# A change to a kernel

A Trainium2 kernel in raw Bass. Each change is traced through the code before it is run; then its result is given, and at the end why.

## The inputs

From the reference program:

~~~python
D_MODEL = 1024
BATCH = 1
SEQ = 512
DEPTH = 1
DEC_BATCH = 1
DEC_SEQ = 32
PAST_LEN = 128
CHUNK = 64
QBLOCK = 128
EPS = 1e-6
NEG_INF = -1e30
A_HEADS = 8
A_HEAD_DIM = 64
A_WIDTH = A_HEADS * A_HEAD_DIM
DECAY_LORA = 64
AAA_LORA = 64
GATE_LORA = 160
A_COLS = 3 * A_WIDTH + DECAY_LORA + AAA_LORA + GATE_LORA
GN_EPS = 64e-5
SPLIT_A = (A_WIDTH, 2 * A_WIDTH, 3 * A_WIDTH, 3 * A_WIDTH + DECAY_LORA,
           3 * A_WIDTH + DECAY_LORA + AAA_LORA)
B_HEADS = 4
B_HEAD_DIM = 64
B_VDIM = 2 * B_HEAD_DIM
B_QK_WIDTH = B_HEADS * 2 * B_HEAD_DIM
B_V_WIDTH = B_HEADS * B_VDIM
B_COLS = 2 * B_QK_WIDTH + B_V_WIDTH
GATE_COLS = 2 * D_MODEL
N_IN = A_COLS + B_COLS + GATE_COLS
SPLIT_IN = (A_COLS, A_COLS + B_QK_WIDTH, A_COLS + 2 * B_QK_WIDTH, A_COLS + B_COLS)
D_FF = ((8 * D_MODEL + 3 * 256 - 1) // (3 * 256)) * 256
kernel_name = 'rwkv7_diffattn_gated_streaming_encoder'
~~~

The reference program's inputs, by name, type and shape:

~~~text
x_prompt: float32 [1, 512, 1024]
x_sample: float32 [1, 32, 1024]
cache_k: float32 [1, 1, 128, 4, 2, 64]
cache_v: float32 [1, 1, 128, 4, 128]
state_wkv: float32 [1, 1, 8, 64, 64]
state_shift: float32 [1, 1, 1, 1824]
norm_mix_pre: float32 [1, 1024]
norm_mix_post: float32 [1, 1024]
norm_ffn_pre: float32 [1, 1024]
norm_ffn_post: float32 [1, 1024]
w_in: float32 [1, 1024, 5408]
b_gate: float32 [1, 2048]
rwkv_mu: float32 [1, 1824]
rwkv_w0: float32 [1, 512]
rwkv_w2: float32 [1, 64, 512]
rwkv_a0: float32 [1, 512]
rwkv_a2: float32 [1, 64, 512]
rwkv_g2: float32 [1, 160, 512]
rwkv_k_k: float32 [1, 512]
rwkv_k_a: float32 [1, 512]
rwkv_r_k: float32 [1, 8, 64]
rwkv_ln_w: float32 [1, 512]
rwkv_ln_b: float32 [1, 512]
diff_lq1: float32 [1, 64]
diff_lk1: float32 [1, 64]
diff_lq2: float32 [1, 64]
diff_lk2: float32 [1, 64]
diff_subln: float32 [1, 128]
w_out_a: float32 [1, 512, 1024]
w_out_b: float32 [1, 512, 1024]
w_o: float32 [1, 1024, 1024]
w_ffn_in: float32 [1, 1024, 5632]
w_ffn_out: float32 [1, 2816, 1024]
~~~

## The kernel

This version passes the check below. Parts that the changes do not touch are left out, as marked.

~~~python
import math
from contextlib import ExitStack
import numpy as np
import concourse.bass as bass
from concourse import mybir
ALU = mybir.AluOpType
ACT = mybir.ActivationFunctionType
AX = mybir.AxisListType
F32 = mybir.dt.float32
F32R = mybir.dt.float32r
P = 128
D = 1024
KT = D // P
SEQ, DEC, PAST = 512, 32, 128
TOK = SEQ + DEC
HALF = TOK // 2
J = TOK + 1
JS = SEQ + 1
CHUNK = 64
NCH = SEQ // CHUNK
EPS = 1e-6
NEG = -1e30
AH, AD = 8, 64
AW = AH * AD
CT = AW // P
GATE_LORA = 160
A_COLS = 3 * AW + 64 + 64 + GATE_LORA
GN_EPS = 64e-5
BH, BD_, BV = 4, 64, 128
BW = BH * BV
N_IN = A_COLS + 3 * BW + 2 * D
D_FF = ((8 * D + 3 * 256 - 1) // (3 * 256)) * 256
FT = D_FF // P
LAM_INIT = 0.8 - 0.6 * math.exp(0.0)
SCALE = BD_ ** -0.5
DECAY = math.exp(-0.5)
LEVELS = [2, 4, 8, 16, 32]
TILES = [(t * P, P) for t in range(SEQ // P)] + [(SEQ, DEC)]
NT = len(TILES)
SAMPLE = NT - 1
NC = 15
CCOL = [min(P * i, A_COLS - P) for i in range(NC)]
CR, CK, CV, CWA, CG, CG2 = 0, 4, 8, 12, 13, 14
G2P = P - 32
PV_SHIFT, PV_MU, PV_W0, PV_A0, PV_KK, PV_KA, PV_RK, PV_LNW, PV_LNB, PV_BG = 0, 15, 30, 34, 38, 42, 46, 50, 54, 58
PV_N = PV_BG + 2 * KT
K_ID, K_SC = 0, P
K_M0 = K_SC + 2 * P
K_LV = K_M0 + P
K_BD = K_LV + len(LEVELS) * 64
K_I64 = K_BD + P
K_SCAN = K_I64 + 64
K_N = K_SCAN + J
# ... lines 54 to 71 left out
DENSE = [("qkv", i) for i in range(12)] + [("c", i) for i in range(NC)]
# ... lines 73 to 76 left out
BLOCK = {d: n for n, d in enumerate(DENSE)}
DOWN_PARTS = [(0, 8), (8, 7), (15, 7)]
UNITS, SEGS = [], []
# ... lines 80 to 91 left out
UNIT_END = {u: max(n for n, s in enumerate(SEGS) if s[0] == u) + 1 for u in range(len(UNITS))}
BLOCK_END = {d: max(n for n, s in enumerate(SEGS) if s[1:] == d) + 1 for d in DENSE}
UNIT_OF = {}
# ... lines 95 to 99 left out
WKV = [(t, g) for t in range(NT) for g in range(2)]
def levels(t):
    return range(len(LEVELS) if t < SAMPLE else len(LEVELS) - 1)
def schedule():
    def dense(kind, i, part=0, parts=1):
        return ("dense", kind, i, part, parts)
    def skew(n, *stages):
        return [(st, i - k) for i in range(n + len(stages) - 1) for k, st in reversed(list(enumerate(stages)))
                if 0 <= i - k < n]
# ... lines 109 to 112 left out
    heads = [(t, h) for t in range(NT) for h in range(BH)]
    s += [("attS", *heads[0]), ("attS", *heads[1])]
    left = 0
    for i, th in enumerate(heads):
        s += pieces[:1] + [("attP", *th)] + pieces[1:2]
        if i + 2 < len(heads):
            s += [("attS", *heads[i + 2])]
        s += pieces[2:3] + [("attO", *th)]
        pieces = pieces[3:]
# ... lines 122 to 129 left out
    for c in range(CT):
        s += [("knorm", c)] + gates[:1]
        gates = gates[1:]
    s += [("krsqrt",)]
    for c in range(CT):
        s += gates[:1] + [("rw1", c)] + gates[1:2] + [("rw2", c)]
        gates = gates[2:]
    s += [("init0",)] + gates
    fill = [dense("outB", i, p, 2) for i in range(8) for p in range(2)]
    for t in range(NT):
        s += [("init",)] if t == SAMPLE else []
        for st in ("tok", "scores", "x0", "gv"):
            s += [("w", st, t, g) for g in range(2)]
        for lv in levels(t):
            for st in ("wm", "wd", "wt"):
                s += [(st, lv, t, g) for g in range(2)]
            s += fill[:1] if lv % 5 else []
            fill = fill[1:] if lv % 5 else fill
        for st in ("wu", "ef", "chain0", "q", "y") + (("chain1",) if t < SAMPLE else ()):
            s += [("w", st, t, g) for g in range(2)]
        if t >= SAMPLE - 1:
            s += [("final", t, g) for g in range(2)]
    assert len(fill) <= 0, len(fill)
    s += [("ymean", c) for c in range(CT)] + [("yvar", c) for c in range(CT)] + [("yfin", c) for c in range(CT)]
    s += [dense("outA", i) for i in range(8)]
    for r, kind in enumerate(("wo", "down")):
        for i in range(8):
            s += [dense(kind, i)] + ([("ztok", r, i - 1)] if i else [])
        s += [("ztok", r, 7)]
        s += skew(NT, "zA0", "zB", "zC") + [("ffn",)] if r == 0 else [("zA1", t) for t in range(NT)]
    return s
SCHEDULE = schedule()
def fills(step):
# ... lines 163 to 179 left out
    if k == "knorm":
        return ["q0", "q1"]
    if k == "rw1":
        return ["w0", "w1", "a0", "a1"]
    if k == "rw2":
        return ["b0", "b1"]
    if k == "init":
        return ["s"]
    if k == "w":
        return {"tok": ["t0", "t1"], "scores": ["b0", "b1", "k0", "k1"], "gv": ["gv"], "x0": ["x"], "wu": ["wu"],
                "ef": ["e0", "e1"] if step[2] < SAMPLE else ["e0"], "chain0": ["c"], "chain1": ["c"],
                "q": ["q"], "y": ["y"]}[step[1]]
    if k in ("wm", "wd", "wt"):
        return [k[1]]
    if k == "final":
        return ["f"]
    if k in ("ymean", "yvar"):
        return ["m0", "m1"]
    if k == "yfin":
        return ["g0", "g1"]
    if k == "ztok":
        return ["z0", "z1"]
    return []
FILL = {}
for _s in SCHEDULE:
    for _f in fills(_s):
        FILL[(_s, _f)] = len(FILL)
def encoder_kernel(nc, i_, o_):
    ctx = ExitStack()
    phase2 = ExitStack()
    region = ExitStack()
    def sb(name, shape, dt=F32, at=ctx):
        return at.enter_context(nc.sbuf_tensor(name, shape, dt))
    def sem(name):
        return ctx.enter_context(nc.semaphore(name))
# ... lines 215 to 233 left out
    C = sb("C", [P, NC, J + 1], at=phase2)
# ... lines 235 to 239 left out
    lt = sb("lt", [P, 2, 4, 2 * P], at=phase2)
    gt = sb("gt", [P, 2, 4, 2 * P], at=phase2)
    X = sb("X", [P, 2, 4, P], at=phase2)
    XT = sb("XT", [P, 2, 4, P], at=phase2)
    ag = sb("ag", [P, 2, 4, 2, 64], at=phase2)
    wu = sb("wu", [P, 2, 4, 2, 64], at=phase2)
# ... lines 246 to 271 left out
    AR = sb("AR", [P, CT, 2, J], at=region)
# ... lines 273 to 277 left out
    tok = sb("tok", [P, 2, 3, 4, 64], at=inner)
    ebd = sb("ebd", [P, 2, 2, 2, P], at=inner)
# ... lines 280 to 293 left out
    S = sb("S", [P, FT, 2, TOK], F32R)
# ... lines 295 to 302 left out
    dps = [ctx.enter_context(nc.psum_tensor(f"dense{i}", [P, 2, 512], F32)) for i in range(2)]
    side = [ctx.enter_context(nc.psum_tensor(f"side{i}", [P, 512], F32)) for i in range(4)]
# ... lines 305 to 309 left out
    filled = sem("filled")
# ... lines 311 to 319 left out
    s_ = {n: sem(n) for n in names.split()}
    x_sems = [sem(f"x_loaded{t}") for t in range(NT)]
    def bank(step, f):
        return side[FILL[(step, f)] % 4]
    def open_bank(pe, step, f):
        n = FILL[(step, f)]
        if n >= 4:
            pe.wait_ge(drained[n % 4], n // 4)
        return side[n % 4]
    def full_bank(eng, step, f):
        n = FILL[(step, f)]
        eng.wait_ge(filled, n + 1)
        return side[n % 4]
    def drain_sem(step, f):
        return drained[FILL[(step, f)] % 4]
    def landed(eng, step, f):
        n = FILL[(step, f)]
        eng.wait_ge(drained[n % 4], n // 4 + 1)
    def block_full(eng, d):
        eng.wait_ge(seg_done, BLOCK_END[d])
        return dps[BLOCK[d] % 2]
    def block_sem(d):
        return dense_read[BLOCK[d] % 2]
    def block_landed(eng, d):
        eng.wait_ge(dense_read[BLOCK[d] % 2], BLOCK[d] // 2 + 1)
    class Chain:
        def __init__(self, eng, s):
            self.eng, self.s, self.count = eng, s, {}
        def __call__(self, ins):
            self.mark(ins, self.s, "")
        def mark(self, ins, s, name):
            self.count[name] = self.count.get(name, 0) + 1
            ins.then_inc(s, 1)
            self.eng.wait_ge(s, self.count[name])
    def x_rows(t):
        return i_["x_prompt"][0, t * P:(t + 1) * P, :] if t < SAMPLE else i_["x_sample"][0, :, :]
    def y_rows(t):
        return o_["y_prompt"][0, t * P:(t + 1) * P, :] if t < SAMPLE else o_["y_sample"][0, :, :]
# ... lines 358 to 364 left out
    block = ctx.enter_context(nc.Block())
    def st_count(t, ch, g):
        return 4 * t + 2 * ch + g + 1
    def key_tiles(t):
        return [(kt * P, P) for kt in range(t + 1)] if t < SAMPLE else [(0, PAST), (PAST, DEC)]
    def chunks(t):
        return [(c, CHUNK) for c in range(2)] if t < SAMPLE else [(0, DEC)]
    def first(t):
        return TILES[t][0] if t < SAMPLE else JS
    N_SMALL, N_ATT = 16, 7
    @block.sync
    def _(sp):
# ... lines 377 to 380 left out
        for u, (kind, n, part) in enumerate(UNITS):
# ... lines 382 to 394 left out
            if kind in ("qkv", "gA", "gB", "c"):
                c0 = CCOL[n] if kind == "c" else COL0[kind] + n * P
                sp.dma_start(dst.rearrange("p (k n) -> p k n", k=KT), w_in[:, :, c0:c0 + P]).then_inc(raw_loaded[slot], 16)
            elif kind in ("outA", "outB"):
                w = w_oa if kind == "outA" else w_ob
                sp.dma_start(dst.rearrange("p (k n) -> p k n", k=CT), w[:, :, n * 256:(n + 1) * 256]).then_inc(
                    raw_loaded[slot], 16)
            elif kind == "wo":
                sp.dma_start(dst.rearrange("p (k n) -> p k n", k=KT), w_o[:, :, n * P:(n + 1) * P]).then_inc(
                    raw_loaded[slot], 16)
            else:
                k0, kn = DOWN_PARTS[part]
                sp.dma_start(dst[:, 0:kn * P].rearrange("p (k n) -> p k n", k=kn),
                             w_fo[:, k0:k0 + kn, n * P:(n + 1) * P]).then_inc(raw_loaded[slot], 16)
    @block.gpsimd
    def _(pool):
        def split(slot):
            nc.gpsimd.tensor_scalar(w_hi[:, slot, :], w_raw[:, slot, :], 1.0, 0.0, ALU.mult, ALU.add).then_inc(hi_split, 1)
        def split_lo(slot):
            nc.gpsimd.tensor_tensor(w_lo[:, slot, :], w_raw[:, slot, :], w_hi[:, slot, :].bitcast(F32),
                                    ALU.subtract).then_inc(w_split, 1)
        def unit(u):
            pool.wait_ge(raw_loaded[u % 2], 16 * (u // 2 + 1))
            if u >= 2:
                pool.wait_ge(seg_done, UNIT_END[u - 2])
            split(u % 2)
            pool.wait_ge(hi_split, u + 1)
            split_lo(u % 2)
# ... lines 423 to 435 left out
    def ffn_mm(pe, three, b, u):
        for n in range(KT):
            ins = three(dps[b % 2], w_hi[:, u % 2, n * P:(n + 1) * P], w_lo[:, u % 2, n * P:(n + 1) * P],
                        h2_hi[:, n, :], h2_lo[:, n, :], n == 0, n == KT - 1)
        ins.then_inc(seg_done, 1)
    def wkv_pe(pe, step, transposes, close):
        t, g = step[2], step[3]
        n, j0 = TILES[t][1], first(t)
        heads = [(c, p) for c in range(2) for p in range(2)]
        if step[0] in ("wm", "wd", "wt"):
            lv = step[1]
            s = LEVELS[lv]
        if step[0] == "wm":
# ... lines 449 to 452 left out
            for h in range(4):
                rhs = X[0:n, g, h, 0:n].rearrange("p (b u s) -> p b u s", u=2, s=s)[:, :, 0, :]
                out = b[0:n, h * 64:h * 64 + n // 2].rearrange("p (b s) -> p b s", s=s)
                ins = pe.matmul(out, lt[0:n, g, h, 0:n], rhs, start=True, stop=True)
            close(ins, step, "m")
            return
        if step[0] == "wd":
            b = open_bank(pe, step, "d")
            landed(pe, ("wm", lv, t, g), "m")
            if lv:
                landed(pe, ("wt", lv - 1, t, g), "t")
            for h in range(4):
                ins = pe.matmul(b[0:n, h * 64:h * 64 + n // 2], XT[0:n, g, h, 0:n], mc[0:n, g, h, 0:n // 2],
                                start=True, stop=True)
            close(ins, step, "d")
            return
        if step[0] == "wt":
            landed(pe, ("wd", lv, t, g), "d")
            transposes(step, "t", [(h * n, X[0:n, g, h, 0:n]) for h in range(4)])
            return
        st = step[1]
        if st == "tok":
            if (t, g) == (0, 0):
                pe.wait_ge(s_["rw_done"], CT)
            transposes(step, "t0", [((2 * q + c) * P, C[:, blk + 2 * g + c, 1 + j0:1 + j0 + n])
                                    for q, blk in enumerate((CR, CK)) for c in range(2)])
            transposes(step, "t1", [(c * P, C[:, CV + 2 * g + c, 1 + j0:1 + j0 + n]) for c in range(2)]
                       + [((2 + c) * P, AR[:, 2 * g + c, 0, j0:j0 + n]) for c in range(2)])
        elif st == "scores":
            for f, blk in (("b", CR), ("k", CK)):
                for p in range(2):
                    b = open_bank(pe, step, f"{f}{p}")
                    lo, hi = 64 * p, 64 * p + 64
                    for c in range(2):
                        ins = pe.matmul(b[0:n, c * 2 * n:(c + 1) * 2 * n].rearrange("p (u i) -> p u i", u=2),
                                        C[lo:hi, blk + 2 * g + c, 1 + j0:1 + j0 + n], AR[lo:hi, 2 * g + c, :, j0:j0 + n],
                                        start=True, stop=True)
                    close(ins, step, f"{f}{p}")
        elif st == "gv":
            b = open_bank(pe, step, "gv")
            landed(pe, ("w", "tok", t, g), "t1")
            landed(pe, ("w", "scores", t, g), "k0")
            landed(pe, ("w", "scores", t, g), "k1")
            for h in range(4):
                ins = pe.matmul(b[0:n, h * 64:(h + 1) * 64], gt[0:n, g, h, 0:n], tok[0:n, g, 2, h, :], start=True, stop=True)
            close(ins, step, "gv")
        elif st == "x0":
            pe.wait_ge(s_["xt_init"], 2 * t + g + 1)
            transposes(step, "x", [(h * n, XT[0:n, g, h, 0:n]) for h in range(4)])
        elif st == "wu":
            b = open_bank(pe, step, "wu")
            landed(pe, ("wt", levels(t)[-1], t, g), "t")
            landed(pe, ("w", "gv", t, g), "gv")
            for h in range(4):
                ins = pe.matmul(b[0:n, h * P:(h + 1) * P], XT[0:n, g, h, 0:n],
                                ag[0:n, g, h, :, :].rearrange("p u v -> p (u v)"), start=True, stop=True)
            close(ins, step, "wu")
        elif st == "ef":
            landed(pe, ("w", "wu", t, g), "wu")
            landed(pe, ("w", "tok", t, g), "t0")
            for ch, ln in chunks(t):
                b = open_bank(pe, step, f"e{ch}")
                r0, r1 = 64 * ch, 64 * ch + ln
                for c, p in heads:
                    h = 2 * c + p
                    out = b[64 * p:64 * p + 64, c * P:(c + 1) * P]
                    pe.matmul(out[:, 0:64], wu[r0:r1, g, h, 0, :], tok[r0:r1, g, 0, h, :], start=True, stop=True)
                    pe.matmul(out[:, 64:P], tok[r0:r1, g, 0, h, :], wu[r0:r1, g, h, 1, :], start=True, stop=False)
                    ins = pe.matmul(out[:, 64:P], tok[r0:r1, g, 1, h, :], tok[r0:r1, g, 2, h, :], start=False, stop=True)
                close(ins, step, f"e{ch}")
        elif st in ("chain0", "chain1"):
            ch = int(st[-1])
            b = open_bank(pe, step, "c")
            landed(pe, ("w", "ef", t, g), f"e{ch}")
            if t == SAMPLE:
                landed(pe, ("init",), "s")
            elif (t, ch) == (0, 0):
                pe.wait_ge(s_["zeroed"], 1)
            else:
                pe.wait_ge(s_["st_bd"], st_count(t - 1 + ch, 1 - ch, g))
            for c in range(2):
                ins = pe.matmul(b[:, c * 64:(c + 1) * 64], ebd[:, g, ch, c, :], mcur[:, g, c, :], start=True, stop=True)
            close(ins, step, "c")
        elif st == "q":
            b = open_bank(pe, step, "q")
            for p in range(2):
                landed(pe, ("w", "scores", t, g), f"b{p}")
            for c, p in heads:
                h = 2 * c + p
                ins = pe.matmul(b[64 * p:64 * p + 64, c * n:(c + 1) * n], wu[0:n, g, h, 0, :], lt[0:n, g, h, P:P + n],
                                start=True, stop=True)
            close(ins, step, "q")
        elif st == "y":
            b = open_bank(pe, step, "y")
            landed(pe, ("w", "q", t, g), "q")
            for c in range(2):
                for p in range(2):
                    h = 2 * c + p
                    out = b[64 * p:64 * p + 64, c * n:(c + 1) * n]
                    pe.matmul(out, wu[0:n, g, h, 1, :], lt[0:n, g, h, P:P + n], start=True, stop=False)
                    pe.matmul(out, tok[0:n, g, 2, h, :], gt[0:n, g, h, P:P + n], start=False, stop=True)
                for ch, ln in chunks(t):
                    if ch:
                        pe.wait_ge(s_["st_bd"], st_count(t, 0, g))
                    ins = pe.matmul(b[:, c * n + 64 * ch:c * n + 64 * ch + ln], mbd[:, g, ch, c, :],
                                    qT[:, g, c, 64 * ch:64 * ch + ln], start=False, stop=True, skip_group_check=True)
            close(ins, step, "y")
    @block.tensor
    def _(pe):
        count = [0]
        def close(ins, step, f):
            assert FILL[(step, f)] == count[0], (step, f)
            count[0] += 1
            ins.then_inc(filled, 1)
        def three(acc, whi, wlo, rhi, rlo, first, final):
            for n, (w, r) in enumerate(((whi, rhi), (whi, rlo), (wlo, rhi))):
                for hf in range(2):
                    ins = pe.matmul(acc[:, hf, 0:HALF], w, r[:, hf * HALF:(hf + 1) * HALF],
                                    start=first and n == 0, stop=final and n == 2)
            return ins
        def dense(kind, i, part, nparts):
            d = (kind, i)
            b = BLOCK[d]
            if kind in ("qkv", "c") and b == 0:
                landed(pe, ("normB", SAMPLE), "n1")
            if kind == "outB":
                landed(pe, ("ofin", SAMPLE), "o")
            if kind == "outA":
                pe.wait_ge(s_["y_done"], 2 * CT)
            if kind == "wo":
                pe.wait_ge(s_["mix_done"], 8)
            if kind == "down":
                pe.wait_ge(s_["f_lo"], FT)
            if b >= 2 and part == 0:
                pe.wait_ge(dense_read[b % 2], b // 2)
            acc = dps[b % 2]
            parts = UNIT_OF[d]
            for p, (u, seg) in enumerate(parts):
                pe.wait_ge(w_split, u + 1)
                if kind in ("outA", "outB"):
                    hi, lo = (y_hi, y_lo) if kind == "outA" else (o_hi, o_lo)
                    ops = [(k * 256 + (i % 2) * P, hi[:, k, :], lo[:, k, :]) for k in range(CT)]
                elif kind == "wo":
                    ops = [(k * P, S[:, k, 0, :], S[:, k, 1, :]) for k in range(KT)]
                elif kind == "down":
                    k0, kn = DOWN_PARTS[p]
                    ops = [(k * P, S[:, k0 + k, 0, :], S[:, k0 + k, 1, :]) for k in range(kn)]
                else:
                    ops = [(k * P, h_hi[:, k, :], h_lo[:, k, :]) for k in range(KT)]
                here = range(len(ops) * part // nparts, len(ops) * (part + 1) // nparts)
                for n in here:
                    c, rh, rl = ops[n]
                    ins = three(acc, w_hi[:, u % 2, c:c + P], w_lo[:, u % 2, c:c + P], rh, rl,
                                p == 0 and n == 0, p == len(parts) - 1 and n == len(ops) - 1)
                if part == nparts - 1:
                    ins.then_inc(seg_done, 1)
        def transposes(step, f, pieces):
            b = open_bank(pe, step, f)
            for c0, src in pieces:
                n, m = src.shape[0], src.shape[1]
                ins = pe.transpose(b[0:m, c0:c0 + n], src, ident[0:n, 0:n])
            close(ins, step, f)
        pe.wait_ge(s_["ident_loaded"], 16)
        for step in SCHEDULE:
# ... lines 617 to 693 left out
            elif k == "rw1":
# ... lines 695 to 697 left out
                for f, lo in (("w", 0), ("a", 64)):
                    for i, (a, b_) in enumerate(((0, HALF), (HALF, J))):
                        b = open_bank(pe, step, f"{f}{i}")
                        close(pe.matmul(b[:, 0:b_ - a], wa2[lo:lo + 64, c * P:(c + 1) * P],
                                        C[lo:lo + 64, CWA, 1 + a:1 + b_], start=True, stop=True), step, f"{f}{i}")
            elif k == "rw2":
                c = step[1]
                pe.wait_ge(s_["rw_bo"], c + 1)
                for i, (a, b_) in enumerate(((0, HALF), (HALF, J))):
                    b = open_bank(pe, step, f"b{i}")
                    close(pe.matmul(b[:, 0:b_ - a], cst[:, K_BD:K_BD + P], tmp[:, 5, a:b_], start=True, stop=True),
                          step, f"b{i}")
            elif k == "init":
                pe.wait_ge(s_["init_loaded"], 32)
                transposes(step, "s", [(c * P, sio[:, c, :]) for c in range(CT)])
            elif k in ("w", "wm", "wd", "wt"):
                wkv_pe(pe, step, transposes, close)
            elif k == "final":
                _, t, g = step
                pe.wait_ge(s_["st_bd"], st_count(t, len(chunks(t)) - 1, g))
                transposes(step, "f", [(c * P, mbd[:, g, len(chunks(t)) % 2, c, :]) for c in range(2)])
            elif k in ("ymean", "yvar"):
                c = step[1]
                if k == "ymean":
                    landed(pe, ("w", "y", SAMPLE, c // 2), "y")
                    src = AR[:, c, 1, :]
                else:
                    pe.wait_ge(s_["y_sq"], c + 1)
                    src = AR[:, c, 0, :]
                for i, (a, b_) in enumerate(((0, HALF), (HALF, J))):
                    b = open_bank(pe, step, f"m{i}")
                    close(pe.matmul(b[:, 0:b_ - a], cst[:, K_BD:K_BD + P], src[:, a:b_], start=True, stop=True),
                          step, f"m{i}")
            elif k == "yfin":
                c = step[1]
                for i, (a, b_) in enumerate(((0, HALF), (HALF, J))):
                    b = open_bank(pe, step, f"g{i}")
                    pe.matmul(b[:, 0:b_ - a], g2a[:, c * P:(c + 1) * P], C[:, CG, 1 + a:1 + b_], start=True, stop=False)
                    close(pe.matmul(b[:, 0:b_ - a], g2b[G2P:P, c * P:(c + 1) * P], C[G2P:P, CG2, 1 + a:1 + b_],
                                    start=False, stop=True), step, f"g{i}")
            elif k == "ztok":
                _, r, i = step
# ... lines 740 to 763 left out
    def _(act):
        A = Chain(act, ach)
        n_stored = [0]
        f_act = nc.scalar.activation
        def store(dst, src):
            act.dma_start(dst, src).then_inc(stored, 16)
            n_stored[0] += 1
        def drain(ins, step, f):
            ins.then_inc(drain_sem(step, f), 1)
        def halves(hi, step, f, t0, n, name, k0):
            b = full_bank(act, step, f)
            f_act(hi[:, k0:k0 + 4, t0:t0 + n], b[:, 0:4 * n].rearrange("p (k n) -> p k n", k=4), ACT.Copy).then_inc(
                s_[name], 1)
        def rows(ap2, r0, n):
            act.dma_start(pv_rows[r0:r0 + n, :], ap2).then_inc(s_["small_loaded"], 16)
# ... lines 779 to 797 left out
        for step in SCHEDULE:
# ... lines 799 to 923 left out
            elif k == "w":
                _, st, t, g = step
                n, j0 = TILES[t][1], first(t)
                if st == "tok":
                    b = full_bank(act, step, "t0")
                    drain(f_act(tok[0:n, g, 0:2, :, :].rearrange("p q h v -> p (q h v)"), b[0:n, 0:512], ACT.Copy), step, "t0")
                    b = full_bank(act, step, "t1")
                    A(f_act(tok[0:n, g, 2, :, :].rearrange("p h v -> p (h v)"), b[0:n, 0:256], ACT.Copy))
                    drain(f_act(ag[0:n, g, :, 0, :], b[0:n, 256:512].rearrange("p (h v) -> p h v", h=4), ACT.Copy), step, "t1")
                elif st == "gv":
                    b = full_bank(act, step, "gv")
                    drain(f_act(ag[0:n, g, :, 1, :], b[0:n, 0:256].rearrange("p (h v) -> p h v", h=4), ACT.Copy), step, "gv")
                elif st == "x0":
                    b = full_bank(act, step, "x")
                    drain(f_act(X[0:n, g, :, 0:n], b[0:n, 0:4 * n].rearrange("p (h i) -> p h i", h=4), ACT.Copy), step, "x")
                elif st == "wu":
                    b = full_bank(act, step, "wu")
                    drain(f_act(wu[0:n, g, :, :, :].rearrange("p h u v -> p (h u v)"), b[0:n, 0:512], ACT.Copy, scale=-1.0),
                          step, "wu")
                elif st == "y":
                    b = full_bank(act, step, "y")
                    drain(f_act(AR[:, 2 * g:2 * g + 2, 1, j0:j0 + n], b[:, 0:2 * n].rearrange("p (c i) -> p c i", c=2),
                                ACT.Copy), step, "y")
            elif k == "wt":
                t, g = step[2], step[3]
                n = TILES[t][1]
                b = full_bank(act, step, "t")
                drain(f_act(XT[0:n, g, :, 0:n], b[0:n, 0:4 * n].rearrange("p (h i) -> p h i", h=4), ACT.Copy), step, "t")
            elif k == "final":
                _, t, g = step
                b = full_bank(act, step, "f")
                act.wait_ge(stored, 16 * n_stored[0])
                bv = b[:, 0:2 * P].rearrange("p (c k) -> p c k", c=2)
                A(f_act(sout[0:64, :, :], bv[0:64, :, 0:64], ACT.Copy))
                drain(f_act(sout[64:P, :, :], bv[64:P, :, 64:P], ACT.Copy), step, "f")
                landed(act, step, "f")
                store(o_["wkv_prompt" if t < SAMPLE else "wkv_sample"][0, 0, 4 * g:4 * g + 4].rearrange(
                    "(c p) v k -> (p v) c k", p=2), sout[:, :, :])
            elif k == "yvar":
                c = step[1]
                for i, (a, b_) in enumerate(((0, HALF), (HALF, J))):
                    b = full_bank(act, step, f"m{i}")
                    drain(f_act(AR[:, c, 0, a:b_], b[:, 0:b_ - a], ACT.Sqrt, scale=1.0 / AD, bias=GN_EPS), step, f"m{i}")
            elif k == "yfin":
                c = step[1]
# ... lines 969 to 997 left out
            elif k == "ffn":
                pa, pb_ = dps[FFN_BLOCK0 % 2], dps[(FFN_BLOCK0 + 1) % 2]
                def pair(j, before):
                    act.wait_ge(seg_done, j * 2 + (FFN_SEG0 + 1))
                    if before:
                        act.wait_ge(dense_read[FFN_BLOCK0 % 2], j + FFN_BLOCK0 // 2)
                    f_act(f_t.rearrange("p (a b) -> p a b", a=2), pa[:, :, 0:HALF], ACT.Tanh, scale=0.5).then_inc(
                        s_["f_tanh"], 1)
                    act.wait_ge(dense_read[(FFN_BLOCK0 + 1) % 2], j + ((FFN_BLOCK0 + 1) // 2 + 1))
                    dst = S[:, bass.ds(j, 1), 0, :] if before else S[:, 0:1, 0, :]
                    f_act(dst, f_s.unsqueeze(1), ACT.Copy, scale=0.5).then_inc(s_["f_hi"], 1)
                pair(0, False)
                with act.Fori(1, FT) as j:
                    pair(j, True)
            elif k == "dense":
# ... lines 1013 to 1029 left out
                elif kind in ("gA", "gB"):
                    col = PV_BG + i + (KT if kind == "gB" else 0)
                    dst = (mb if kind == "gB" else ga)[:, i, :].rearrange("p (a b) -> p a b", a=2)
                    f_act(dst, acc[:, :, 0:HALF], ACT.Tanh, scale=0.5, bias=pvh[:, col:col + 1]).then_inc(block_sem(d), 1)
                elif kind in ("wo", "down"):
                    if d == ("wo", 0):
# ... lines 1036 to 1045 left out
        act.wait_ge(stored, 16 * n_stored[0])
        act.wait_ge(kout_stored[0], 16 * 3)
        act.wait_ge(kout_stored[1], 16 * 2)
    @block.vector
    def _(dve):
        V = Chain(dve, vch)
        vec = nc.vector
        def drain(ins, step, f):
            ins.then_inc(drain_sem(step, f), 1)
            landed(dve, step, f)
        def low(hi, lo, step, f, t0, n, name, count, k0):
            b = full_bank(dve, step, f)
            dve.wait_ge(s_[name], count)
            drain(vec.tensor_tensor(lo[:, k0:k0 + 4, t0:t0 + n], b[:, 0:4 * n].rearrange("p (k n) -> p k n", k=4),
                                    hi[:, k0:k0 + 4, t0:t0 + n].bitcast(F32), ALU.subtract), step, f)
        for step in SCHEDULE:
            k = step[0]
            if k == "params":
                landed(dve, step, "pv")
# ... lines 1065 to 1179 left out
            elif k == "rw2":
                c = step[1]
                V(vec.tensor_tensor(t1, t4, t1, ALU.mult))
                dve.wait_ge(s_["rw_e2"], c + 1)
                V(vec.tensor_tensor(AR[:, c, 0, :], t4, t0, ALU.mult))
                V(vec.tensor_tensor(C[:, CR + c, 1:1 + J], t1, t2, ALU.mult))
                for i, (a, b_) in enumerate(((0, HALF), (HALF, J))):
                    b = full_bank(dve, step, f"b{i}")
# ... lines 1188 to 1190 left out
            elif k == "init0":
                V(vec.memset(sio[:, :, :], 0.0))
                V(vec.memset(ebd[:, :, :, :], 0.0))
                V(vec.memset(mcur[:, :, :, :], 0.0))
                V.mark(vec.memset(mbd[:, :, :, :, :], 0.0), s_["zeroed"], "zeroed")
            elif k == "init":
                b = full_bank(dve, step, "s")
                bv = b[:, 0:512].rearrange("p (g c k) -> p g c k", g=2, c=2)
                for g in range(2):
                    V(vec.tensor_copy(mbd[:, g, 0, :, :], bv[:, g, :, :]))
                V(vec.tensor_copy(mcur[0:64, :, :, :], bv[0:64, :, :, 0:64]))
                drain(vec.tensor_copy(mcur[64:P, :, :, :], bv[64:P, :, :, 64:P]), step, "s")
            elif k == "w":
                _, st, t, g = step
                n, j0 = TILES[t][1], first(t)
                if st == "scores":
                    mask = cst[0:n, K_SC:K_SC + 2 * P].rearrange("p (u i) -> p u i", u=2)[:, :, 0:n]
                    mask = mask.unsqueeze(1).broadcast_to([n, 2, 2, n])
                    for f, dst in (("b", lt), ("k", gt)):
                        for p in range(2):
                            b = full_bank(dve, step, f"{f}{p}")
                            o = dst[0:n, g, p::2, :].rearrange("p c (u i) -> p c u i", u=2)[:, :, :, 0:n]
                            drain(vec.tensor_tensor(o, b[0:n, 0:4 * n].rearrange("p (c u i) -> p c u i", c=2, u=2), mask,
                                                    ALU.mult), step, f"{f}{p}")
                elif st == "x0":
                    m0 = cst[0:n, K_M0:K_M0 + n].unsqueeze(1).broadcast_to([n, 4, n])
                    idb = ident[0:n, 0:n].unsqueeze(1).broadcast_to([n, 4, n])
                    xt = XT[0:n, g, :, 0:n]
                    V(vec.tensor_tensor(xt, lt[0:n, g, :, 0:n], m0, ALU.mult))
                    V.mark(vec.tensor_tensor(xt, idb, xt, ALU.subtract), s_["xt_init"], "xt_init")
                elif st == "ef":
                    for ch, ln in chunks(t):
                        b = full_bank(dve, step, f"e{ch}")
                        bv = b[:, 0:2 * P].rearrange("p (c u k) -> p c u k", c=2, u=2)
                        for p in range(2):
                            lo, hi = 64 * p, 64 * p + 64
                            i64 = cst[lo:hi, K_I64:K_I64 + 64].unsqueeze(1).broadcast_to([64, 2, 64])
                            V(vec.tensor_tensor(ebd[lo:hi, g, ch, :, lo:hi], bv[lo:hi, :, 0, :], i64, ALU.add))
                        drain(vec.tensor_copy(ff[:, g, ch, :, :], bv[:, :, 1, :]), step, f"e{ch}")
                elif st in ("chain0", "chain1"):
                    ch = int(st[-1])
                    b = full_bank(dve, step, "c")
                    q = 2 * t + ch if t < SAMPLE else NCH
                    drain(vec.tensor_tensor(mt[:, g, :, :], b[:, 0:P].rearrange("p (c v) -> p c v", c=2), ff[:, g, ch, :, :],
                                            ALU.add), step, "c")
                    pe_ = pend[:, 2 * g:2 * g + 2, q:q + 1]
                    for p in range(2):
                        lo, hi = 64 * p, 64 * p + 64
                        vec.tensor_tensor(mbd[lo:hi, g, 1 - ch, :, lo:hi], mt[lo:hi, g, :, :],
                                          pe_[lo:hi].broadcast_to([64, 2, 64]), ALU.mult)
                    V.mark(vec.tensor_tensor(mcur[:, g, :, :], mt[:, g, :, :], pe_.broadcast_to([P, 2, 64]), ALU.mult),
                           s_["st_bd"], "st_bd")
                elif st == "q":
                    b = full_bank(dve, step, "q")
                    drain(vec.tensor_tensor(qT[:, g, :, 0:n], b[:, 0:2 * n].rearrange("p (c i) -> p c i", c=2),
                                            AR[:, 2 * g:2 * g + 2, 1, j0:j0 + n], ALU.add), step, "q")
            elif k == "wm":
                _, lv, t, g = step
                n = TILES[t][1]
                b = full_bank(dve, step, "m")
                mask = cst[0:n, K_LV + 64 * lv:K_LV + 64 * lv + n // 2].unsqueeze(1).broadcast_to([n, 4, n // 2])
                drain(vec.tensor_tensor(mc[0:n, g, :, 0:n // 2], b[0:n, 0:256].rearrange("p (h i) -> p h i", h=4)[:, :, 0:n // 2],
                                        mask, ALU.mult), step, "m")
            elif k == "wd":
                _, lv, t, g = step
                n = TILES[t][1]
                s = LEVELS[lv]
                b = full_bank(dve, step, "d")
                xv = X[0:n, g, :, 0:n].rearrange("p h (b u s) -> p h b u s", u=2, s=s)[:, :, :, 0, :]
                bv = b[0:n, 0:256].rearrange("p (h i) -> p h i", h=4)[:, :, 0:n // 2].rearrange("p h (b s) -> p h b s", s=s)
                drain(vec.tensor_tensor(xv, xv, bv, ALU.subtract), step, "d")
            elif k == "ymean":
                c = step[1]
                for i, (a, b_) in enumerate(((0, HALF), (HALF, J))):
                    b = full_bank(dve, step, f"m{i}")
                    drain(vec.scalar_tensor_tensor(out=AR[:, c, 1, a:b_], in0=b[:, 0:b_ - a], scalar=-1.0 / AD,
                                                   in1=AR[:, c, 1, a:b_], op0=ALU.mult, op1=ALU.add), step, f"m{i}")
                V.mark(vec.tensor_tensor(AR[:, c, 0, :], AR[:, c, 1, :], AR[:, c, 1, :], ALU.mult), s_["y_sq"], "y_sq")
            elif k == "yfin":
                c = step[1]
                y = AR[:, c, 1, :]
                landed(dve, ("yvar", c), "m0")
                landed(dve, ("yvar", c), "m1")
                V(vec.reciprocal(AR[:, c, 0, :], AR[:, c, 0, :]))
                V(vec.tensor_tensor(y, y, AR[:, c, 0, :], ALU.mult))
                V(vec.tensor_scalar(y, y, pv[:, PV_LNW + c:PV_LNW + c + 1], pv[:, PV_LNB + c:PV_LNB + c + 1], ALU.mult, ALU.add))
                V(vec.tensor_tensor(y, y, bonus[:, c, :], ALU.add))
                for i, (a, b_) in enumerate(((0, HALF), (HALF, J))):
                    b = full_bank(dve, step, f"g{i}")
                    drain(vec.tensor_tensor(AR[:, c, 1, a:b_], b[:, 0:b_ - a], AR[:, c, 1, a:b_], ALU.mult), step, f"g{i}")
                for i, (a, b_, u) in enumerate(((0, SEQ, 0), (SEQ, TOK, JS))):
                    dve.wait_ge(s_["y_hi_done"], 2 * c + i + 1)
                    V.mark(vec.tensor_tensor(y_lo[:, c, a:b_], AR[:, c, 1, u:u + b_ - a], y_hi[:, c, a:b_].bitcast(F32),
                                             ALU.subtract), s_["y_done"], "y_done")
            elif k == "ztok":
                _, r, i = step
                b = full_bank(dve, step, "z0")
                drain(vec.tensor_copy(z[:, 0:4, i * P:(i + 1) * P], b[:, 0:512].rearrange("p (t n) -> p t n", t=4)), step, "z0")
                b = full_bank(dve, step, "z1")
                drain(vec.tensor_copy(z[0:DEC, SAMPLE, i * P:(i + 1) * P], b[0:DEC, 0:P]), step, "z1")
            elif k in ("zA0", "zA1"):
# ... lines 1292 to 1298 left out
                V(vec.scalar_tensor_tensor(out=z[0:n, t, :], in0=z[0:n, t, :], scalar=rstd[0:n, t:t + 1],
                                           in1=gain[0:n, :], op0=ALU.mult, op1=ALU.mult))
                dst = x1 if r == 0 else z
                V.mark(vec.tensor_tensor(dst[0:n, t, :], x1[0:n, t, :], z[0:n, t, :], ALU.add), s_["zres"], "zres")
            elif k == "zB":
                t = step[1]
# ... lines 1305 to 1315 left out
            elif k == "ffn":
# ... lines 1317 to 1320 left out
                def pair(j, loop):
# ... lines 1322 to 1328 left out
                    vec.tensor_tensor(fs2, fs2, dps[sb_][:, :, 0:HALF], ALU.mult).then_inc(dense_read[sb_], 1)
                    dve.wait_ge(dense_read[sb_], j + (b0 + 1))
                    dve.wait_ge(s_["f_hi"], j + 1)
                    hi = S[:, bass.ds(j, 1), 0, :] if loop else S[:, 0:1, 0, :]
# ... lines 1333 to 1338 left out
            elif k == "dense":
# ... lines 1340 to 1349 left out
                elif kind == "outA":
                    block_landed(dve, ("gA", i))
                    acc = block_full(dve, d)
                    vec.scalar_tensor_tensor(out=mixt[:, :].rearrange("p (a b) -> p a b", a=2),
                                             in0=ga[:, i, :].rearrange("p (a b) -> p a b", a=2), scalar=1.0,
                                             in1=acc[:, :, 0:HALF], op0=ALU.add, op1=ALU.mult).then_inc(block_sem(d), 1)
                    block_landed(dve, d)
                    block_landed(dve, ("outB", i))
# ... lines 1358 to 1363 left out
_INS = ["x_prompt", "x_sample", "cache_k", "cache_v", "state_wkv", "state_shift", "norm_mix_pre", "norm_mix_post",
# ... lines 1365 to 1367 left out
_OUTS = [("y_prompt", (1, SEQ, D)), ("y_sample", (1, DEC, D)), ("k_prompt", (1, 1, SEQ, BH, 2, BD_)),
# ... lines 1369 to 1371 left out
def kernel(**inputs):
# ... lines 1373 to 1375 left out
    arrays, ins, outs = {}, {}, {}
    for name in _INS:
        a = np.ascontiguousarray(inputs[name])
        arrays[f"in_{name}"] = a
        ins[name] = nc.dram_tensor(f"in_{name}", a.shape, F32, kind="ExternalInput").ap()
    arrays["in_cst"] = constants()
    ins["cst"] = nc.dram_tensor("in_cst", (P, K_N), F32, kind="ExternalInput").ap()
    for name, shape in _OUTS:
        outs[name] = nc.dram_tensor(f"out_{name}", shape, F32, kind="ExternalOutput").ap()
# ... lines 1385 to 1388 left out
~~~

## The check

Each version is built for the chip and then run in the instruction-level simulator with its race detector on. The run must end, and the outputs must be finite and agree with the reference within bounds. A version can fail by a data race, a semaphore race, a deadlock, NaN or inf, wrong values, a read of memory that it has not written, or a refusal by the build. The simulator fills memory that was never written with NaN and refuses most reads of bytes that still belong to an earlier tile.

## Change 1, to the kernel above

~~~diff
--- before.py
+++ after.py
@@ -136,20 +136,28 @@
         gates = gates[2:]
     s += [("init0",)] + gates
     fill = [dense("outB", i, p, 2) for i in range(8) for p in range(2)]
+    def filler(n):
+        out, fill[:n] = fill[:n], []
+        return out
     for t in range(NT):
         s += [("init",)] if t == SAMPLE else []
-        for st in ("tok", "scores", "x0", "gv"):
+        for st in ("tok", "sb", "sk"):
+            s += [("w", st, t, g) for g in range(2)]
+        s += filler(1)
+        for st in ("x0", "gv"):
             s += [("w", st, t, g) for g in range(2)]
         for lv in levels(t):
             for st in ("wm", "wd", "wt"):
                 s += [(st, lv, t, g) for g in range(2)]
-            s += fill[:1] if lv % 5 else []
-            fill = fill[1:] if lv % 5 else fill
-        for st in ("wu", "ef", "chain0", "q", "y") + (("chain1",) if t < SAMPLE else ()):
+        s += filler(1)
+        for st in ("wu", "ef", "chain0", "q", "ya"):
+            s += [("w", st, t, g) for g in range(2)]
+        s += filler(2 if t == 0 else 1)
+        for st in ("yb",) + (("chain1",) if t < SAMPLE else ()):
             s += [("w", st, t, g) for g in range(2)]
         if t >= SAMPLE - 1:
             s += [("final", t, g) for g in range(2)]
-    assert len(fill) <= 0, len(fill)
+    assert not fill
     s += [("ymean", c) for c in range(CT)] + [("yvar", c) for c in range(CT)] + [("yfin", c) for c in range(CT)]
     s += [dense("outA", i) for i in range(8)]
     for r, kind in enumerate(("wo", "down")):
@@ -186,9 +194,9 @@
     if k == "init":
         return ["s"]
     if k == "w":
-        return {"tok": ["t0", "t1"], "scores": ["b0", "b1", "k0", "k1"], "gv": ["gv"], "x0": ["x"], "wu": ["wu"],
+        return {"tok": ["t0", "t1"], "sb": ["b0", "b1"], "sk": ["k0", "k1"], "ya": [], "gv": ["gv"], "x0": ["x"], "wu": ["wu"],
                 "ef": ["e0", "e1"] if step[2] < SAMPLE else ["e0"], "chain0": ["c"], "chain1": ["c"],
-                "q": ["q"], "y": ["y"]}[step[1]]
+                "q": ["q"], "yb": ["y"]}[step[1]]
     if k in ("wm", "wd", "wt"):
         return [k[1]]
     if k == "final":
@@ -478,21 +486,21 @@
                                     for q, blk in enumerate((CR, CK)) for c in range(2)])
             transposes(step, "t1", [(c * P, C[:, CV + 2 * g + c, 1 + j0:1 + j0 + n]) for c in range(2)]
                        + [((2 + c) * P, AR[:, 2 * g + c, 0, j0:j0 + n]) for c in range(2)])
-        elif st == "scores":
-            for f, blk in (("b", CR), ("k", CK)):
-                for p in range(2):
-                    b = open_bank(pe, step, f"{f}{p}")
-                    lo, hi = 64 * p, 64 * p + 64
-                    for c in range(2):
-                        ins = pe.matmul(b[0:n, c * 2 * n:(c + 1) * 2 * n].rearrange("p (u i) -> p u i", u=2),
-                                        C[lo:hi, blk + 2 * g + c, 1 + j0:1 + j0 + n], AR[lo:hi, 2 * g + c, :, j0:j0 + n],
-                                        start=True, stop=True)
-                    close(ins, step, f"{f}{p}")
+        elif st in ("sb", "sk"):
+            f, blk = ("b", CR) if st == "sb" else ("k", CK)
+            for p in range(2):
+                b = open_bank(pe, step, f"{f}{p}")
+                lo, hi = 64 * p, 64 * p + 64
+                for c in range(2):
+                    ins = pe.matmul(b[0:n, c * 2 * n:(c + 1) * 2 * n].rearrange("p (u i) -> p u i", u=2),
+                                    C[lo:hi, blk + 2 * g + c, 1 + j0:1 + j0 + n], AR[lo:hi, 2 * g + c, :, j0:j0 + n],
+                                    start=True, stop=True)
+                close(ins, step, f"{f}{p}")
         elif st == "gv":
             b = open_bank(pe, step, "gv")
             landed(pe, ("w", "tok", t, g), "t1")
-            landed(pe, ("w", "scores", t, g), "k0")
-            landed(pe, ("w", "scores", t, g), "k1")
+            landed(pe, ("w", "sk", t, g), "k0")
+            landed(pe, ("w", "sk", t, g), "k1")
             for h in range(4):
                 ins = pe.matmul(b[0:n, h * 64:(h + 1) * 64], gt[0:n, g, h, 0:n], tok[0:n, g, 2, h, :], start=True, stop=True)
             close(ins, step, "gv")
@@ -536,24 +544,28 @@
         elif st == "q":
             b = open_bank(pe, step, "q")
             for p in range(2):
-                landed(pe, ("w", "scores", t, g), f"b{p}")
+                landed(pe, ("w", "sb", t, g), f"b{p}")
             for c, p in heads:
                 h = 2 * c + p
                 ins = pe.matmul(b[64 * p:64 * p + 64, c * n:(c + 1) * n], wu[0:n, g, h, 0, :], lt[0:n, g, h, P:P + n],
                                 start=True, stop=True)
             close(ins, step, "q")
-        elif st == "y":
-            b = open_bank(pe, step, "y")
+        elif st == "ya":
+            b = open_bank(pe, ("w", "yb", t, g), "y")
+            for c, p in heads:
+                h = 2 * c + p
+                out = b[64 * p:64 * p + 64, c * n:(c + 1) * n]
+                pe.matmul(out, wu[0:n, g, h, 1, :], lt[0:n, g, h, P:P + n], start=c == 0, stop=False,
+                          skip_group_check=c > 0)
+                pe.matmul(out, tok[0:n, g, 2, h, :], gt[0:n, g, h, P:P + n], start=False, stop=True,
+                          skip_group_check=c > 0)
+        elif st == "yb":
+            b = bank(step, "y")
             landed(pe, ("w", "q", t, g), "q")
-            for c in range(2):
-                for p in range(2):
-                    h = 2 * c + p
-                    out = b[64 * p:64 * p + 64, c * n:(c + 1) * n]
-                    pe.matmul(out, wu[0:n, g, h, 1, :], lt[0:n, g, h, P:P + n], start=True, stop=False)
-                    pe.matmul(out, tok[0:n, g, 2, h, :], gt[0:n, g, h, P:P + n], start=False, stop=True)
-                for ch, ln in chunks(t):
-                    if ch:
-                        pe.wait_ge(s_["st_bd"], st_count(t, 0, g))
+            for ch, ln in chunks(t):
+                if ch:
+                    pe.wait_ge(s_["st_bd"], st_count(t, 0, g))
+                for c in range(2):
                     ins = pe.matmul(b[:, c * n + 64 * ch:c * n + 64 * ch + ln], mbd[:, g, ch, c, :],
                                     qT[:, g, c, 64 * ch:64 * ch + ln], start=False, stop=True, skip_group_check=True)
             close(ins, step, "y")
@@ -719,7 +731,7 @@
             elif k in ("ymean", "yvar"):
                 c = step[1]
                 if k == "ymean":
-                    landed(pe, ("w", "y", SAMPLE, c // 2), "y")
+                    landed(pe, ("w", "yb", SAMPLE, c // 2), "y")
                     src = AR[:, c, 1, :]
                 else:
                     pe.wait_ge(s_["y_sq"], c + 1)
@@ -940,7 +952,7 @@
                     b = full_bank(act, step, "wu")
                     drain(f_act(wu[0:n, g, :, :, :].rearrange("p h u v -> p (h u v)"), b[0:n, 0:512], ACT.Copy, scale=-1.0),
                           step, "wu")
-                elif st == "y":
+                elif st == "yb":
                     b = full_bank(act, step, "y")
                     drain(f_act(AR[:, 2 * g:2 * g + 2, 1, j0:j0 + n], b[:, 0:2 * n].rearrange("p (c i) -> p c i", c=2),
                                 ACT.Copy), step, "y")
@@ -1052,7 +1064,6 @@
         vec = nc.vector
         def drain(ins, step, f):
             ins.then_inc(drain_sem(step, f), 1)
-            landed(dve, step, f)
         def low(hi, lo, step, f, t0, n, name, count, k0):
             b = full_bank(dve, step, f)
             dve.wait_ge(s_[name], count)
@@ -1203,16 +1214,18 @@
             elif k == "w":
                 _, st, t, g = step
                 n, j0 = TILES[t][1], first(t)
-                if st == "scores":
+                if st in ("sb", "sk"):
                     mask = cst[0:n, K_SC:K_SC + 2 * P].rearrange("p (u i) -> p u i", u=2)[:, :, 0:n]
                     mask = mask.unsqueeze(1).broadcast_to([n, 2, 2, n])
-                    for f, dst in (("b", lt), ("k", gt)):
-                        for p in range(2):
-                            b = full_bank(dve, step, f"{f}{p}")
-                            o = dst[0:n, g, p::2, :].rearrange("p c (u i) -> p c u i", u=2)[:, :, :, 0:n]
-                            drain(vec.tensor_tensor(o, b[0:n, 0:4 * n].rearrange("p (c u i) -> p c u i", c=2, u=2), mask,
-                                                    ALU.mult), step, f"{f}{p}")
-                elif st == "x0":
+                    f, dst = ("b", lt) if st == "sb" else ("k", gt)
+                    for p in range(2):
+                        b = full_bank(dve, step, f"{f}{p}")
+                        o = dst[0:n, g, p::2, :].rearrange("p c (u i) -> p c u i", u=2)[:, :, :, 0:n]
+                        drain(vec.tensor_tensor(o, b[0:n, 0:4 * n].rearrange("p (c u i) -> p c u i", c=2, u=2), mask,
+                                                ALU.mult), step, f"{f}{p}")
+                    if st == "sk":
+                        continue
+                    landed(dve, step, "b1")
                     m0 = cst[0:n, K_M0:K_M0 + n].unsqueeze(1).broadcast_to([n, 4, n])
                     idb = ident[0:n, 0:n].unsqueeze(1).broadcast_to([n, 4, n])
                     xt = XT[0:n, g, :, 0:n]
@@ -1225,7 +1238,7 @@
                         for p in range(2):
                             lo, hi = 64 * p, 64 * p + 64
                             i64 = cst[lo:hi, K_I64:K_I64 + 64].unsqueeze(1).broadcast_to([64, 2, 64])
-                            V(vec.tensor_tensor(ebd[lo:hi, g, ch, :, lo:hi], bv[lo:hi, :, 0, :], i64, ALU.add))
+                            vec.tensor_tensor(ebd[lo:hi, g, ch, :, lo:hi], bv[lo:hi, :, 0, :], i64, ALU.add)
                         drain(vec.tensor_copy(ff[:, g, ch, :, :], bv[:, :, 1, :]), step, f"e{ch}")
                 elif st in ("chain0", "chain1"):
                     ch = int(st[-1])
@@ -1233,6 +1246,7 @@
                     q = 2 * t + ch if t < SAMPLE else NCH
                     drain(vec.tensor_tensor(mt[:, g, :, :], b[:, 0:P].rearrange("p (c v) -> p c v", c=2), ff[:, g, ch, :, :],
                                             ALU.add), step, "c")
+                    landed(dve, step, "c")
                     pe_ = pend[:, 2 * g:2 * g + 2, q:q + 1]
                     for p in range(2):
                         lo, hi = 64 * p, 64 * p + 64
@@ -1265,6 +1279,8 @@
                     b = full_bank(dve, step, f"m{i}")
                     drain(vec.scalar_tensor_tensor(out=AR[:, c, 1, a:b_], in0=b[:, 0:b_ - a], scalar=-1.0 / AD,
                                                    in1=AR[:, c, 1, a:b_], op0=ALU.mult, op1=ALU.add), step, f"m{i}")
+                landed(dve, step, "m0")
+                landed(dve, step, "m1")
                 V.mark(vec.tensor_tensor(AR[:, c, 0, :], AR[:, c, 1, :], AR[:, c, 1, :], ALU.mult), s_["y_sq"], "y_sq")
             elif k == "yfin":
                 c = step[1]
@@ -1278,6 +1294,8 @@
                 for i, (a, b_) in enumerate(((0, HALF), (HALF, J))):
                     b = full_bank(dve, step, f"g{i}")
                     drain(vec.tensor_tensor(AR[:, c, 1, a:b_], b[:, 0:b_ - a], AR[:, c, 1, a:b_], ALU.mult), step, f"g{i}")
+                landed(dve, step, "g0")
+                landed(dve, step, "g1")
                 for i, (a, b_, u) in enumerate(((0, SEQ, 0), (SEQ, TOK, JS))):
                     dve.wait_ge(s_["y_hi_done"], 2 * c + i + 1)
                     V.mark(vec.tensor_tensor(y_lo[:, c, a:b_], AR[:, c, 1, u:u + b_ - a], y_hi[:, c, a:b_].bitcast(F32),
~~~

### Trace

1. Inventory, in diff order.
 - `schedule`: `filler(n)` deals the 16 outB half-blocks; `scores` splits into `sb` and `sk`; `y` splits into `ya` and `yb`.
 - `fills`: `sb` owns b0/b1, `sk` owns k0/k1, `ya` owns none, `yb` owns y.
 - PE `sb`/`sk`: same matmuls, new order; `gv` and `q` wait under the new names.
 - PE `ya`/`yb`: the wu/tok half and the mbd/qT half of y; start flags change to `start=c == 0`.
 - PE `ymean` and ACT: renamed to `yb`.
 - DVE `drain`: loses `landed(dve, step, f)`.
 - DVE `sb`: takes over the XT initialisation; `landed(dve, step, "b1")` added.
 - DVE `ef`: the ebd writes lose their V wait.
 - DVE chain, `ymean`, `yfin`: explicit `landed` added.

2. Filler count. Each t takes 1 after `sk`, 1 after the level loop, and 2 (t=0) or 1 after `ya`: 4+3+3+3+3 = 16. `fill` has 8·2 = 16, so `assert not fill` holds. The slice assignment evaluates its right side first and empties the list in place, so block order is kept.

3. Can a filler between `ya` and `yb` deadlock? PE dense waits on `w_split` (Pool) and `dense_read[b % 2]` (an earlier block). DVE and ACT meet the same step after q and before yb/chain1. Neither needs yb to finish an earlier dense block, and no printed dense wait points forward.

4. Bank numbering. `ya` opens `FILL[(("w","yb",t,g),"y")]`. Call it n for g=0. The fills before it are c0=n-4, c1=n-3, q0=n-2, q1=n-1. `ya` g0 therefore waits for the chain0 g0 drain, and `ya` g1 (bank n+1) for the chain0 g1 drain. DVE does both before q, so they arrive. Dense accumulates in `dps`, and `yb` g0 and g1 close n and n+1 in order, so the count assert holds. ACT waits `filled` ≥ n+1, which only the close of yb g0 can produce. The y bank stays untouched by ACT and DVE between the halves.

5. Accumulation bits, t=0, n=128. The Trainium skill's PSUM page says a first matmul clears bits over the whole 2 KiB bank on the quadrants written.
 - Head (c=0,p=0) starts on partitions 0-63, clearing quadrants 0-1, then adds its second product on columns 0-127.
 - (0,1) clears quadrants 2-3 only.
 - (1,0) and (1,1) write columns 128-255 with start False; their bits are clear, so the first product overwrites and the second adds.
 - `yb` writes all 128 partitions over columns already marked, so it adds.
 Does any later start wipe c=0? None is issued in that bank, which matters now that the mbd product comes after c=1. Sample, n=32, has the same pattern on columns 0-63. The c=1 and yb matmuls carry `skip_group_check`; the c=0 groups open and stop normally.

6. `ya` no longer has `landed q` in front; are its operands ready? wu: `ef` on PE waited `landed wu`. lt: `q` waited b0 and b1 of `sb`. gt and tok[2]: `gv` waited k0, k1 and t1. All precede `ya` on the in-order PE. qT is read only in `yb`, after `landed q`.

7. mbd in `yb`. ch=0 reads mbd[0], covered by chain0's wait on `st_count(t - 1, 1, g)` = 4t-1+g (t=2: 7, 8), the zeroed wait, or `init`. ch=1 waits `st_count(t,0,g)` = 4t+g+1, met by chain0 in the DVE order. chain1 overwrites mbd[0] only after its own c fill, issued after `yb`. At the sample, `init` follows `final` in PE order and its fill gates the DVE write.

8. XT written earlier, in `sb`. Old readers of XT[g] are PE wd/wu of t-1, and the ACT writes of t-1 were awaited by wu. DVE has passed `full_bank(b1)`, whose PE matmul follows wu(t-1). PE matmuls complete in program order, so the reuse is ordered. `x0` still waits `xt_init` ≥ 2t+g+1, and the marks come in that order: 1,2 at t=0, 5,6 at t=2, 9,10 at t=4.

9. The mask product reads lt heads p=0 and p=1 but waits only b1. Is b0's write covered? The two drains run consecutively on DVE; the PSUM page calls that queue strict FIFO, so b1's completion increment follows b0's. The skill warns that without a semaphore a same-engine read can be stale, but here a semaphore on the later writer exists. The same ordering carries the unmarked mbd writes before `st_bd`.

10. `drain` without `landed`: which later DVE reads lose cover?
 - ff, written in `ef`, read in chain: `full_bank(c)` follows PE's `landed e{ch}`. Closed through PE.
 - X, in-place in wd: d(lv+1) follows wt lv on PE, which waits `landed d(lv)`.
 - mt: explicit `landed(dve, step, "c")` before mbd and mcur read it.
 - AR in `ymean`: m0 and m1 both awaited before the square. In `yfin`: g0 and g1 awaited before y_lo.
 - mc, qT, lt, gt and mcur go to PE, which waits on the drain or on a later state mark.
 - z from `ztok`, and whatever the left-out rw2, attention, knorm and zA lines drain: the deciding lines are left out, so nothing is concluded from them.

11. ebd without V. The two p writes touch disjoint diagonal blocks; the ff copy after them carries the drain, and PE chain waits it. Same FIFO argument as step 9, and the last read of the PSUM bank is that copy, so reopening is safe. Rewriting ebd at t+1 follows e{ch}'s fill, which follows the PE chain of t. No VectorE op here has two SBUF inputs in different quadrants: bv is PSUM, and i64 shares ebd's partitions.

12. Splitting the score order. t0/t1 for both g, then b0,b1 of g0, b0,b1 of g1, then k0,k1: each fill reopens the bank of the fill four earlier. sk g0 waits for sb g0 drains, which DVE performs without needing sk. The XT work between them waits only on vch, xt_init and b1. lt(t) and gt(t) overwrite data read by ya(t-1), which precedes yb's close and these fills on PE. The `continue` leaves an if chain, so it skips only the mask work.

13. Weighing. Every printed place has its wait or an in-order path. The riskiest new access is the deferred accumulation into the y bank, closed by `start=c == 0` plus the whole-bank clear; next is the lt read after only `landed(dve, step, "b1")`, closed by DVE order. What remains is a left-out DVE line that relied on the removed wait, which would be a data race. The forecast is a pass.

Verdict before the run: it passes the check (chance of passing: 77 in 100).

### Result

The version passed the check.

## Why change 1 passed

A near version failed with a data race:

~~~text
RaceCondition: Single-core race (core 0)
READ(AR) without proper synchronization with prior op WRITE(AR) which is DVE instruction #679, but this READ is only synchronized with DVE instructions through #677.
Prior Instruction I-10403 : DVE TensorScalarPtr wait:S[filled]>=436 out=[dt.float32@AR_set+545:[[4360, 128], [1, 272]]] in=[dt.float32@side3_set:[[512, 128], [1, 272]], -0.015625, dt.float32@AR_set+545:[[4360, 128], [1, 272]]] op0=AluOpType.mult reverse0=False op1=AluOpType.add reverse1=False apply_transpose=False is_tensor_scalar_addr=False is_scalar_tensor_tensor=True is_tensor_tensor_scan=False negate_second_output=False  update:S[drained3]++1
[cut]
~~~

From that version to this one:

~~~diff
--- before.py
+++ after.py
@@ -556,6 +556,8 @@
                 h = 2 * c + p
                 out = b[64 * p:64 * p + 64, c * n:(c + 1) * n]
-                pe.matmul(out, wu[0:n, g, h, 1, :], lt[0:n, g, h, P:P + n], start=True, stop=False)
-                pe.matmul(out, tok[0:n, g, 2, h, :], gt[0:n, g, h, P:P + n], start=False, stop=True)
+                pe.matmul(out, wu[0:n, g, h, 1, :], lt[0:n, g, h, P:P + n], start=c == 0, stop=False,
+                          skip_group_check=c > 0)
+                pe.matmul(out, tok[0:n, g, 2, h, :], gt[0:n, g, h, P:P + n], start=False, stop=True,
+                          skip_group_check=c > 0)
         elif st == "yb":
             b = bank(step, "y")
@@ -1278,4 +1280,6 @@
                     drain(vec.scalar_tensor_tensor(out=AR[:, c, 1, a:b_], in0=b[:, 0:b_ - a], scalar=-1.0 / AD,
                                                    in1=AR[:, c, 1, a:b_], op0=ALU.mult, op1=ALU.add), step, f"m{i}")
+                landed(dve, step, "m0")
+                landed(dve, step, "m1")
                 V.mark(vec.tensor_tensor(AR[:, c, 0, :], AR[:, c, 1, :], AR[:, c, 1, :], ALU.mult), s_["y_sq"], "y_sq")
             elif k == "yfin":
@@ -1291,4 +1295,6 @@
                     b = full_bank(dve, step, f"g{i}")
                     drain(vec.tensor_tensor(AR[:, c, 1, a:b_], b[:, 0:b_ - a], AR[:, c, 1, a:b_], ALU.mult), step, f"g{i}")
+                landed(dve, step, "g0")
+                landed(dve, step, "g1")
                 for i, (a, b_, u) in enumerate(((0, SEQ, 0), (SEQ, TOK, JS))):
                     dve.wait_ge(s_["y_hi_done"], 2 * c + i + 1)
~~~

The easiest break is `drain` losing `landed(dve, step, f)`: every later DVE read of a drained result then needs its own cover. In `ymean`, two halves write `AR[:, c, 1, a:b_]` and the square reads all of `AR[:, c, 1, :]`. Here `landed(dve, step, "m0")` and `landed(dve, step, "m1")` stand between them.

The near version lacks those two waits and raced. Its prior write is the scalar -0.015625 (-1/64) op on 272 columns at AR offset 545, that is `c = 0`, `u = 1`, first half, from side3. `filled` >= 436 is fill 435, and 435 % 4 = 3. The message does not name the reader; the square is the likely one, with cover only through #677 while the write is #679. In the original kernel the wait inside `drain` protected it.

The rule comes from the message and the Trainium skill's VectorE page: queue order does not make a same-engine read after write safe; a semaphore wait does. `yfin` also gets `landed` for g0 and g1 before `y_lo`; the near version lacks these too, and the printed part of the message reports only the `ymean` write.

The y bank holds because `start=c == 0` leaves no clear after the c=0 columns (skill page on PSUM); no printed run isolates it.

On a chip. No chip run of this version is shown, and a pass in the simulator leaves that open.

The trace in hindsight. The forecast was right. Step 10 decided it: it listed the later DVE readers and closed `ymean` with m0 and m1, `yfin` with g0 and g1.

Step 8 is incomplete where it says "Old readers of XT[g] are PE wd/wu of t-1": `x0` also transposes XT. It precedes them on PE, so the order stands.

Recounted and correct: 16 fillers, banks n-4 to n+1, counts 7 and 8, marks 9 and 10.

The pass settles, for the checker, step 9's doubt that b1's wait also covers b0's write, and step 10's left-out rw2, attention, knorm and zA lines, which it rightly did not guess at.

To carry over. When a wait is taken out of a shared drain helper, list every later same-engine read or overwrite of a drained result, and every later overwrite of what the drained instruction read, and find its own wait, an explicit drain or a path through another engine; several partial writes read as one whole need the last of them covered.
